# A change to a kernel

A Trainium2 kernel in Tile for eight cores. Each change is traced through the code before it is run; then its result is given, and at the end why.

## The inputs

From the reference program:

~~~python
D_MODEL = 1024
BATCH = 1
SEQ = 128
DEPTH = 2
DEC_BATCH = 1
DEC_SEQ = 256
PAST_LEN = 128
GRID_W = 64
N_ATTN_LAYERS = (DEPTH + 1) // 2
N_FOURIER_LAYERS = DEPTH // 2
HEAD_DIM = 64
ATTN_WIDTH = D_MODEL // 2
N_HEADS = ATTN_WIDTH // HEAD_DIM
N_KV_HEADS = N_HEADS // 4
KV_GROUPS = N_HEADS // N_KV_HEADS
KV_WIDTH = N_KV_HEADS * HEAD_DIM
WINDOW = 128
Q_BLOCK = 128
POOL_WINDOWS = (2, 4, 8, 16)
POOL_GROUPS = len(POOL_WINDOWS)
POOL_WIDTH = D_MODEL // 2
POOL_GROUP_DIM = POOL_WIDTH // POOL_GROUPS
MIX_IN_A = ATTN_WIDTH + 2 * KV_WIDTH + POOL_WIDTH
MIX_OUT_A = ATTN_WIDTH + POOL_WIDTH
FOURIER_GROUPS = 4
FOURIER_WIDTH = D_MODEL
FOURIER_GROUP_DIM = FOURIER_WIDTH // FOURIER_GROUPS
N_EXPERT_GROUPS = 4
EXPERTS_PER_GROUP = 4
N_EXPERTS = N_EXPERT_GROUPS * EXPERTS_PER_GROUP
TOP_K = 2
D_EXPERT = D_MODEL // 2
ROPE_THETA = 10000.0
EPS = 1e-6
NEG = -1e30
kernel_name = "hybrid_dit_window_pool_fourier_hmoe_step"
~~~

The reference program's inputs, by name, type and shape, before any split over the cores:

~~~text
x_prompt: bfloat16 [1, 128, 1024]
x_sample: bfloat16 [1, 256, 1024]
cache_k: bfloat16 [1, 1, 128, 2, 64]
cache_v: bfloat16 [1, 1, 128, 2, 64]
c: bfloat16 [1, 1024]
c_ctx: bfloat16 [1024]
ada_w: bfloat16 [2, 1024, 6144]
ada_b: bfloat16 [2, 6144]
norm_mix: bfloat16 [2, 1024]
norm_ffn: bfloat16 [2, 1024]
a_w_in: bfloat16 [1, 1024, 1280]
a_q_norm: bfloat16 [1, 64]
a_k_norm: bfloat16 [1, 64]
a_sink: bfloat16 [1, 8]
pool_w: bfloat16 [1, 4, 128, 128]
pool_scale: bfloat16 [1, 512]
a_w_out: bfloat16 [1, 1024, 1024]
f_w_in: bfloat16 [1, 1024, 1024]
f_w_out: bfloat16 [1, 1024, 1024]
router_g_w: bfloat16 [2, 1024, 4]
router_g_b: bfloat16 [2, 4]
router_e_w: bfloat16 [2, 1024, 16]
router_e_b: bfloat16 [2, 16]
moe_w1: bfloat16 [2, 16, 1024, 512]
moe_w3: bfloat16 [2, 16, 1024, 512]
moe_w2: bfloat16 [2, 16, 512, 1024]
~~~

## The kernel

This version passes the check below.

~~~python
import numpy as np
from contextlib import ExitStack
import ml_dtypes
import concourse.bass as bass
from concourse import mybir
from concourse.kernels.custom_comms import mesh
F32 = mybir.dt.float32
BF = mybir.dt.bfloat16
FH = mybir.dt.float16
ALU = mybir.AluOpType
ACT = mybir.ActivationFunctionType
AX = mybir.AxisListType
G8 = [list(range(8))]
CAP = 96
EIGHT = ("core_a", "core_b", "hbm")
def input_shard_spec():
    return {
        "c": (None, EIGHT),
        "c_ctx": (EIGHT,),
        "ada_w": (None, EIGHT, None),
        "cache_k": (None, None, None, "core_a", None),
        "cache_v": (None, None, None, "core_a", None),
        "a_sink": (None, EIGHT),
        "pool_w": (None, ("core_a", "core_b"), None, "hbm"),
        "pool_scale": (None, EIGHT),
        "f_w_in": (None, None, ("core_a", "core_b")),
        "moe_w1": (None, EIGHT, None, None),
        "moe_w3": (None, EIGHT, None, None),
        "moe_w2": (None, EIGHT, None, None),
    }
def _constants():
    f = {}
    bf, fh = ml_dtypes.bfloat16, np.float16
    eye = np.eye(128, dtype=np.float32)
    t = np.arange(256)
    band = np.where(np.abs(t[:, None] - t[None, :]) <= 128, 0.0, -1e30)
    band = band.reshape(2, 128, 256).transpose(1, 0, 2).reshape(128, 512)
    blk2 = np.zeros((128, 2), np.float32)
    blk2[:64, 0] = 1
    blk2[64:, 1] = 1
    f["kb"] = np.concatenate([eye, band, blk2], 1).astype(bf)
    fr = 10000.0 ** (-np.arange(16, dtype=np.float64) / 16)
    cos = np.zeros((128, 256))
    sin = np.zeros((128, 256))
    rot = np.zeros((128, 128))
    for p in range(128):
        d = p % 64
        pos = (t // 64) if d < 32 else (t % 64)
        i = d % 32
        a = pos * fr[i % 16]
        cos[p], sin[p] = np.cos(a), np.sin(a)
        if i < 16:
            rot[p + 16, p] = -1.0
        else:
            rot[p - 16, p] = 1.0
    f["rope"] = np.stack([cos, sin], 1).astype(np.float32)
    tri = (np.arange(128)[:, None] < np.arange(128)[None, :]).astype(np.float32)
    iota = np.tile(1000.0 + np.arange(128), (128, 1))
    f["kh"] = np.concatenate([eye, tri + 1000 * eye, iota, rot], 1).astype(fh)
    pool = []
    for w in (2, 4, 8, 16):
        def mat(T):
            n = np.arange(T)
            lo = np.clip(n - w // 2, 0, T)
            hi = np.clip(n + w // 2, 0, T)
            m = ((n[None, :] >= lo[:, None]) & (n[None, :] < hi[:, None])) / (hi - lo)[:, None]
            return (m - np.eye(T)).T
        ms = mat(256).reshape(2, 128, 256).transpose(1, 0, 2).reshape(128, 512)
        pool.append(np.concatenate([mat(128), ms], 1))
    f["pool"] = np.stack(pool).astype(fh)
    n = np.arange(256)
    an = 2 * np.pi * (np.outer(n, n) % 256) / 256
    cc, sc = np.cos(an) / 16, np.sin(an) / 16
    ch = []
    for h in range(2):
        m = np.concatenate([cc[:, h * 128 : h * 128 + 128], sc[:, h * 128 : h * 128 + 128]], 1)
        ch.append(m.reshape(2, 128, 256).transpose(1, 0, 2).reshape(128, 512))
    f["chan"] = np.stack(ch).astype(fh)
    a1 = 2 * np.pi * (np.outer(n[:128], n[:128]) % 128) / 128
    r1 = 1 / np.sqrt(128.0)
    pr = np.concatenate([np.cos(a1) * r1, -np.sin(a1) * r1], 1)
    sm = np.stack([cc, -sc], 0).reshape(2, 2, 128, 256).transpose(2, 0, 1, 3).reshape(128, 1024)
    f["dft"] = np.concatenate([pr, sm], 1).astype(fh)
    return f
def kernel(tc, ins, outs):
    nc = tc.nc
    C = {k: nc.inline_tensor(v, name="cst_" + k) for k, v in _constants().items()}
    pid = nc.sync.partition_id()
    with ExitStack() as st:
        sb = st.enter_context(tc.sbuf_pool(name="sb", bufs=1))
        wp = st.enter_context(tc.sbuf_pool(name="wp", bufs=2))
        ps = st.enter_context(tc.psum_pool(name="ps", bufs=7))
        psw = st.enter_context(tc.psum_pool(name="psw", bufs=1))
        st.enter_context(tc.manual_schedule(engines={mybir.EngineType.SP, mybir.EngineType.PE, mybir.EngineType.Pool}))
        _body(nc, tc, ins, outs, C, pid, sb, wp, ps, psw, st)
def _body(nc, tc, ins, outs, C, pid, sb, wp, ps, psw, st):
    V, S, P, T = nc.vector, nc.scalar, nc.gpsimd, nc.tensor
    dma = nc.sync.dma_start
    I32 = mybir.dt.int32
    early_cm = tc.sbuf_pool(name="early", bufs=1)
    scratch = [early_cm.__enter__()]
    def t_(name, shape, dt=F32, tag=None):
        return sb.tile(shape, dt, name=name, tag=tag or name)
    def e_(name, shape, dt=F32, tag=None):
        return scratch[0].tile(shape, dt, name=name, tag=tag or name)
    def w_(name, shape, dt=F32):
        return wp.tile(shape, dt, name=name)
    def bank(shape, dt=F32):
        return ps.tile(shape, dt, name="bk")
    def mm(out, lhsT, rhs, start=True, stop=True):
        T.matmul(out, lhsT, rhs, start=start, stop=stop)
    queue = []
    def after(i, j):
        tc.add_manual_dep(i.ins, j.ins.name, mybir.DependencyInfo(mybir.DependencyClass.Sync, mybir.DependencyReason.DATA), reason="pace")
    def bulk(out, in_):
        i = dma(out=out, in_=in_)
        if len(queue) >= 2:
            after(i, queue[-2])
        queue.append(i)
        return i
    xc = {"n": 0}
    def open_exchanges(outs_):
        if xc.get("cm"):
            xc["cm"].__exit__(None, None, None)
        xc["cm"] = tc.collective(replica_groups=G8, shared_outs=outs_, sems=len(outs_))
        xc["cc"] = xc["cm"].__enter__()
        xc["n"] = 0
    def bcast(out, in_, **kw):
        cc, sem = xc["cc"], xc["cc"].sems[xc["n"]]
        xc["n"] += 1
        cc.remote_dma_broadcast_einops(out, in_, remote_sem=sem, **kw)
        cc.wait_inc(sem, 16, acquire=[out])
    mhalf = t_("mhalf", [128, 8])
    P.memset(mhalf[:], -0.5)
    def rsq(out, in_, scale, shape, nm):
        m = t_("rq" + nm, shape)
        V.tensor_scalar(m[:], in_, scale, 1e-6, ALU.mult, ALU.add)
        n = 1
        for d in shape[1:]:
            n *= d
        P.tensor_tensor(out, m[:], mhalf[0 : shape[0], 0:n], ALU.pow)
    wm = t_("wm", [128, 512], FH)
    V.memset(wm[:], 0.0)
    wmb = psw.tile([128, 512], F32, name="wmb")
    def keep_warm(n):
        for _ in range(n):
            mm(wmb[:], wm[:, 0:128], wm[:])
    shr = t_("shr", [128, 1024], FH)
    strm = t_("strm", [128, 3, 128], FH)
    ones1 = t_("ones1", [128, 1], BF)
    onesh = t_("onesh", [128, 128], FH)
    one1 = t_("one1", [1, 48])
    rb = {"Gw": t_("Gw", [128, 3, 2, 128], FH), "acts": [t_("act%d" % e, [128, 4, 128], FH) for e in range(2)]}
    P.memset(shr[:], 0.0)
    P.memset(strm[:], 0.0)
    P.memset(strm[:, 0, 0:1], 1.0)
    P.memset(strm[:, 1:3, 1:2], 1.0)
    P.memset(ones1[:], 1.0)
    P.memset(onesh[:], 1.0)
    P.memset(one1[:], 1.0)
    P.memset(rb["Gw"][:], 0.0)
    for e in range(2):
        P.memset(rb["acts"][e][:], 0.0)
    mr = {(l, g): t_("mr%d%s" % (l, g), [128, 8, n]) for l, g, n in ((0, "a", 32), (0, "b", 64), (1, "c", 32), (1, "d", 64))}
    orecv = t_("orecv", [128, 8, 48], FH)
    frecv = t_("frecv", [128, 8, 48], FH)
    rall = t_("rall", [128, 3])
    kvall = t_("kvall", [128, 8, 128], BF)
    open_exchanges([mr[0, "a"][:], mr[0, "b"][:], orecv[:], kvall[:]])
    warm = t_("warm", [128, 2])
    V.memset(warm[:], 0.0)
    S.activation(warm[:], warm[:], ACT.Tanh)
    cT = t_("cT", [128, 2], BF)
    dma(out=cT[:, 0:1], in_=ins["c_ctx"][:].rearrange("(p a) -> p a", a=1))
    dma(out=cT[:, 1:2], in_=ins["c"][0].rearrange("(p a) -> p a", a=1))
    ada = {}
    ada[0, 0] = t_("ada00", [128, 3072], BF, "w1_10")
    ada[0, 1] = t_("ada01", [128, 3072], BF, "w3_10")
    dma(out=ada[0, 0][:, 0:2048], in_=ins["ada_w"][0, :, 0:2048])
    xt = e_("xt", [128, 3, 1024], BF)
    xs = ins["x_sample"][0].rearrange("(a p) d -> p a d", p=128)
    dma(out=xt[:, 1, :], in_=xs[:, 0])
    dma(out=xt[:, 2, :], in_=xs[:, 1])
    dma(out=xt[:, 0, :], in_=ins["x_prompt"][0])
    kh = t_("kh", [128, 512], FH)
    dma(out=kh[:], in_=C["kh"][:])
    idh, tri, iota, rot = (kh[:, 128 * i : 128 * i + 128] for i in range(4))
    rows = e_("rows", [128, 128], BF)
    dma(out=rows[0:96, :], in_=ins["ada_b"].rearrange("l (c p) -> (l c) p", p=128))
    dma(out=rows[96:112, :], in_=ins["norm_mix"].rearrange("l (c p) -> (l c) p", p=128))
    dma(out=rows[112:128, :], in_=ins["norm_ffn"].rearrange("l (c p) -> (l c) p", p=128))
    kb = t_("kb", [128, 642], BF)
    dma(out=kb[:], in_=C["kb"][:])
    idb, band, blk2 = kb[:, 0:128], kb[:, 128:640].rearrange("p (a b) -> p a b", a=2), kb[:, 640:642]
    win = ins["a_w_in"][0].rearrange("(k p) n -> p k n", p=128)
    wqk = e_("wqk", [128, 8, 128], BF)
    wvu = e_("wvu", [128, 8, 192], BF)
    wfirst = dma(out=wqk[:, :, 0:64], in_=win[:, :, bass.ds(pid * 64, 64)])
    dma(out=wqk[:, :, 64:128], in_=win[:, :, bass.ds((pid // 4) * 64 + 512, 64)])
    dma(out=wvu[:, :, 0:64], in_=win[:, :, bass.ds((pid // 4) * 64 + 640, 64)])
    dma(out=wvu[:, :, 64:192], in_=win[:, :, bass.ds((pid // 2) * 128 + 768, 128)])
    gq = t_("gq", [128, 1], BF)
    dma(out=gq[0:64, :], in_=ins["a_q_norm"][0].rearrange("(p a) -> p a", a=1))
    dma(out=gq[64:128, :], in_=ins["a_k_norm"][0].rearrange("(p a) -> p a", a=1))
    rope = e_("rope", [128, 2, 256])
    dma(out=rope[:], in_=C["rope"][:])
    for i in range(2):
        bulk(ada[0, 1][:, 1536 * i : 1536 * i + 1536], ins["ada_w"][0, :, 3072 + 1536 * i : 4608 + 1536 * i])
    dma(out=ada[0, 0][:, 2048:3072], in_=ins["ada_w"][0, :, 2048:3072])
    sink = t_("sink", [128, 1], BF)
    dma(out=sink[:], in_=ins["a_sink"][0:1, 0:1].to_broadcast([128, 1]))
    ckv = e_("ckv", [128, 2, 64], BF)
    dma(out=ckv[:, 0, :], in_=ins["cache_k"][0, 0, :, 0, :])
    dma(out=ckv[:, 1, :], in_=ins["cache_v"][0, 0, :, 0, :])
    poolm = e_("poolm", [128, 640], FH)
    dma(out=poolm[:], in_=C["pool"][bass.ds(pid // 2, 1)].rearrange("a p n -> (a p) n"))
    pw = e_("pw", [128, 64], BF)
    dma(out=pw[:], in_=ins["pool_w"][0, 0])
    osc = t_("osc", [128, 1], BF)
    V.memset(osc[0:64, :], 1.0)
    dma(out=osc[64:128, :], in_=ins["pool_scale"][0].rearrange("(p a) -> p a", a=1))
    xo = e_("xo", [48, 1024], BF)
    dma(out=xo[0:16, :], in_=ins["x_prompt"][0, bass.ds(pid * 16, 16), :])
    dma(out=xo[16:32, :], in_=ins["x_sample"][0, bass.ds(pid * 16, 16), :])
    dma(out=xo[32:48, :], in_=ins["x_sample"][0, bass.ds(pid * 16 + 128, 16), :])
    wr = [t_("wr%d" % l, [128, 8, 20], BF) for l in range(2)]
    br = [t_("br%d" % l, [1, 20], BF) for l in range(2)]
    def load_router(l):
        dma(out=wr[l][:, :, 0:4], in_=ins["router_g_w"][l].rearrange("(k p) n -> p k n", p=128))
        dma(out=wr[l][:, :, 4:20], in_=ins["router_e_w"][l].rearrange("(k p) n -> p k n", p=128))
        dma(out=br[l][:, 0:4], in_=ins["router_g_b"][l : l + 1])
        dma(out=br[l][:, 4:20], in_=ins["router_e_b"][l : l + 1])
    load_router(0)
    fwi = t_("fwi", [128, 8, 256], BF)
    bulk(fwi[:], ins["f_w_in"][0].rearrange("(k p) n -> p k n", p=128))
    chan = t_("chan", [128, 2, 256], FH)
    dma(out=chan[:], in_=C["chan"][bass.ds(pid % 2, 1)].rearrange("a p (c n) -> (a p) c n", c=2))
    fT = t_("fT", [128, 2, 1024], BF)
    wout = t_("wout", [128, 8, 1024], BF)
    for i in range(2):
        for h in range(2):
            bulk(wout[64 * i : 64 * i + 64, 4 * h : 4 * h + 4], ins["a_w_out"][0, 512 * i + 256 * h : 512 * i + 256 * h + 256].rearrange("(r p) n -> p r n", p=64))
    W1, W3, W2 = {}, {}, {}
    def load_w13(l, e):
        g = "%d%d" % {(1, 0): (0, 0), (1, 1): (1, 0)}.get((l, e), (l, e))
        W1[l, e] = t_("w1_%d%d" % (l, e), [128, 8, 512], BF, "w1_" + g)
        W3[l, e] = t_("w3_%d%d" % (l, e), [128, 8, 512], BF, "w3_" + g)
        for W, nm in ((W1, "moe_w1"), (W3, "moe_w3")):
            for h in range(2):
                bulk(W[l, e][:, 4 * h : 4 * h + 4, :], ins[nm][l, e, 512 * h : 512 * h + 512].rearrange("(k p) n -> p k n", p=128))
    def load_w2(l, e):
        g = "%d%d" % {(1, 0): (0, 0), (1, 1): (1, 0)}.get((l, e), (l, e))
        W2[l, e] = t_("w2_%d%d" % (l, e), [128, 4, 1024], BF, "w2_" + g)
        for h in range(2):
            bulk(W2[l, e][:, 2 * h : 2 * h + 2, :], ins["moe_w2"][l, e, 256 * h : 256 * h + 256].rearrange("(k p) n -> p k n", p=128))
    load_w13(0, 0)
    sl = t_("sl", [128, 2])
    th0 = t_("th0", [128, 2])
    sc = t_("sc", [128, 4], FH)
    S.activation(th0[:], cT[:], ACT.Tanh, scale=0.5)
    V.tensor_scalar(sl[:], cT[:], 0.5, None, ALU.mult)
    V.scalar_tensor_tensor(sl[:], th0[:], 1.0, sl[:], ALU.add, ALU.mult)
    V.tensor_copy(sc[:, 0:2], sl[:])
    V.tensor_tensor(sc[:, 2:4], sl[:], sc[:, 0:2], ALU.subtract)
    M = [t_("M%d" % l, [128, 48, 2]) for l in range(2)]
    rowT = t_("rowT", [128, 128])
    pend = {}
    def mods_mm(l, c0, n, tag):
        a = bank([128, n, 4])
        for i in range(n):
            q = (c0 + i) % 24
            w = ada[l, (c0 + i) // 24][:, q * 128 : q * 128 + 128]
            mm(a[:, i, :], w, sc[:])
        lo = t_("ml" + tag, [128, n, 2])
        snd = t_("ms" + tag, [128, n, 2])
        rcv = mr[l, tag]
        S.copy(lo[:], a[:, :, 2:4])
        return V.tensor_tensor(snd[:], a[:, :, 0:2], lo[:], ALU.add), rcv, snd
    def mods_send(l, c0, n, tag, done=None):
        i, rcv, snd = done or mods_mm(l, c0, n, tag)
        bcast(rcv[:], snd[:].rearrange("p n c -> p (n c)"), repeat="R p f -> S p R f")
        pend[tag] = (l, c0, n, rcv)
        return i
    def mods_recv(tag):
        l, c0, n, rcv = pend[tag]
        m = M[l][:, c0 : c0 + n, :]
        V.tensor_reduce(m.rearrange("p n c -> p (n c)"), rcv[:].rearrange("p r f -> p f r"), AX.X, ALU.add)
        V.tensor_tensor(m, m, rowT[:, 48 * l + c0 : 48 * l + c0 + n].unsqueeze(2).to_broadcast([128, n, 2]), ALU.add)
    def gs_of(l, v, row0, nm):
        g = t_(nm, [128, 8, 2])
        V.scalar_tensor_tensor(g[:], M[l][:, v * 8 : v * 8 + 8, :], 1.0, rowT[:, row0 : row0 + 8].unsqueeze(2).to_broadcast([128, 8, 2]), ALU.add, ALU.mult)
        return g
    def expand(src, nm, tag=None):
        e = t_(nm, [128, 8, 48], F32, tag)
        P.tensor_copy(e[:, :, 0:16], src[:, :, 0:1].to_broadcast([128, 8, 16]))
        P.tensor_copy(e[:, :, 16:48], src[:, :, 1:2].to_broadcast([128, 8, 32]))
        return e
    snd_a = mods_send(0, 0, 16, "a")
    after(wfirst, snd_a)
    keep_warm(7)
    rps = bank([128, 128], BF)
    T.transpose(rps[:], rows[:], idb)
    S.copy(rowT[:], rps[:])
    keep_warm(3)
    ssx = t_("ssx", [128, 3])
    junk = e_("junk", [128, 1024], BF, "h0")
    junk2 = e_("junk2", [128, 1024], BF)
    rsx = t_("rsx", [128, 3])
    xn = e_("xn", [128, 3, 1024], FH)
    xnT = e_("xnT", [128, 8, 384], FH)
    for i in (1, 2, 0):
        if i == 2:
            V.scalar_tensor_tensor(junk2[:], xt[:, i, :], 1.0, xt[:, i, :], ALU.mult, ALU.mult, accum_out=ssx[:, i : i + 1])
        else:
            S.activation(junk[:], xt[:, i, :], ACT.Square, accum_out=ssx[:, i : i + 1])
        rsq(rsx[:, i : i + 1], ssx[:, i : i + 1], 1.0 / 1024, [128, 1], "x%d" % i)
        V.tensor_scalar(xn[:, i, :], xt[:, i, :], rsx[:, i : i + 1], None, ALU.mult)
        b = bank([128, 8, 128], FH)
        for k in range(8):
            T.transpose(b[:, k, :], xn[:, i, k * 128 : k * 128 + 128], idh)
        S.copy(xnT[:, 0:4, i * 128 : i * 128 + 128], b[:, 0:4])
        V.tensor_copy(xnT[:, 4:8, i * 128 : i * 128 + 128], b[:, 4:8])
    idf = t_("idf", [128, 128])
    P.tensor_copy(idf[:], idh)
    gf = t_("gf", [128, 1])
    P.tensor_scalar(gf[0:64, :], gq[0:64, :], 0.125, None, ALU.mult)
    P.tensor_copy(gf[64:128, :], gq[64:128, :])
    mods_recv("a")
    gs0 = gs_of(0, 1, 96, "gs0")
    h0 = e_("h0", [128, 8, 384], FH)
    for k in range(8):
        for c, a, b in ((0, 0, 128), (1, 128, 384)):
            o, i_, g, m = h0[:, k, a:b], xnT[:, k, a:b], gs0[:, k, c : c + 1], M[0][:, k, c : c + 1]
            if c == 0 and k % 2:
                P.tensor_scalar(o, i_, g, m, ALU.mult, ALU.add)
            elif c == 1 and k % 2:
                S.activation(o, i_, ACT.Identity, scale=g, bias=m)
            else:
                V.tensor_scalar(o, i_, g, m, ALU.mult, ALU.add)
    z = bank([128, 384])
    for k in range(8):
        mm(z[:], wqk[:, k, :], h0[:, k, :], k == 0, k == 7)
    sq = e_("sq", [128, 384], BF)
    S.activation(sq[:], z[:], ACT.Square)
    zg = e_("zg", [128, 384])
    V.tensor_scalar(zg[:], z[:], gf[:], None, ALU.mult)
    vu = e_("vu", [128, 3, 192], FH)
    ss = bank([128, 3, 2])
    def vu_tile(i):
        b = bank([128, 192])
        for k in range(8):
            mm(b[:], h0[:, k, i * 128 : i * 128 + 128], wvu[:, k, :], k == 0, k == 7)
        S.copy(vu[:, i, :], b[:])
    vu_tile(0)
    for i in range(3):
        mm(ss[:, i, :], sq[:, i * 128 : i * 128 + 128], blk2)
    rz = e_("rz", [128, 3, 2])
    rsq(rz[:].rearrange("p a b -> p (a b)"), ss[:].rearrange("p a b -> p (a b)"), 1.0 / 64, [128, 6], "z")
    vu_tile(1)
    vu_tile(2)
    rzx = e_("rzx", [128, 3, 2, 64])
    V.tensor_copy(rzx[:], rz[:].unsqueeze(3).to_broadcast([128, 3, 2, 64]))
    rzb = bank([128, 384])
    for i in range(3):
        mm(rzb[:, i * 128 : i * 128 + 128], rzx[:, i].rearrange("p a b -> p (a b)"), idf[:])
    zn = e_("zn", [128, 384], FH)
    V.tensor_tensor(zn[:], zg[:], rzb[:], ALU.mult)
    ckT = e_("ckT", [64, 128], BF)
    b = bank([64, 128], BF)
    T.transpose(b[:], ckv[:, 0, :], idb)
    S.copy(ckT[:], b[:])
    pb = bank([128, 384])
    mm(pb[:, 0:128], vu[:, 0, 64:192], poolm[:, 0:128])
    mm(pb[:, 128:384], vu[:, 1, 64:192], poolm[:, 128:384], True, False)
    mm(pb[:, 128:384], vu[:, 2, 64:192], poolm[:, 384:640], False, True)
    pooled = e_("pooled", [128, 384], FH)
    S.copy(pooled[:], pb[:])
    rp = bank([128, 256])
    mm(rp[:], rot, zn[:, 128:384])
    qkp = e_("qkp", [64, 2, 384], FH)
    V.tensor_copy(qkp[:, 0, 0:128], zn[0:64, 0:128])
    V.tensor_copy(qkp[:, 1, 0:128], zn[64:128, 0:128])
    t1 = e_("t1", [128, 256])
    t2 = e_("t2", [128, 256])
    V.tensor_tensor(t1[:], zn[:, 128:384], rope[:, 0, :], ALU.mult)
    V.tensor_tensor(t2[:], rp[:], rope[:, 1, :], ALU.mult)
    V.tensor_tensor(qkp[:, 0, 128:384], t1[0:64], t2[0:64], ALU.add)
    V.tensor_tensor(qkp[:, 1, 128:384], t1[64:128], t2[64:128], ALU.add)
    snk = t_("snk", [128, 1])
    P.tensor_copy(snk[:], sink[:])
    oscf = t_("oscf", [128, 1])
    P.tensor_copy(oscf[:], osc[:])
    mods_send(0, 16, 32, "b")
    ob = bank([128, 384])
    sco, pes, dgs = [], [], []
    for i in range(3):
        q = qkp[:, 0, i * 128 : i * 128 + 128]
        n = 128 if i == 0 else 384
        s = bank([128, n])
        if i == 0:
            mm(s[:], q, qkp[:, 1, 0:128])
        else:
            mm(s[:, 0:256], q, qkp[:, 1, 128:384], True, False)
            mm(s[:, 0:256], idb, band[:, i - 1, :], False, True)
            mm(s[:, 256:384], q, ckT[:])
        sco.append(s)
    mm(ob[64:128, :], pw[:], pooled[:])
    pT = e_("pT", [128, 3, 384], FH)
    for i in range(3):
        n = 128 if i == 0 else 384
        s = sco[i]
        m = e_("m%d" % i, [128, 1])
        V.tensor_reduce(m[:], s[:], AX.X, ALU.max)
        nm = e_("nm%d" % i, [128, 1])
        V.tensor_scalar(nm[:], m[:], snk[:], -1.0, ALU.max, ALU.mult)
        pe = e_("pe%d" % i, [128, 384], FH)
        den = e_("den%d" % i, [128, 1])
        esk = e_("esk%d" % i, [128, 1])
        S.activation(esk[:], snk[:], ACT.Exp, bias=nm[:])
        S.activation(pe[:, 0:n], s[:], ACT.Exp, bias=nm[:], accum_out=den[:])
        V.tensor_tensor(den[:], den[:], esk[:], ALU.add)
        V.reciprocal(den[:], den[:])
        dg = e_("dg%d" % i, [128, 128], FH)
        V.tensor_scalar(dg[:], idh, den[:], None, ALU.mult)
        pes.append(pe)
        dgs.append(dg)
    pbk = []
    for i in range(3):
        n = 128 if i == 0 else 384
        b = bank([128, 384])
        for j in range(n // 128):
            mm(b[:, j * 128 : j * 128 + 128], pes[i][:, j * 128 : j * 128 + 128], dgs[i][:])
        (S.copy if i == 2 else V.tensor_copy)(pT[:, i, 0:n], b[:, 0:n])
    for i in range(3):
        o = ob[0:64, i * 128 : i * 128 + 128]
        if i == 0:
            mm(o, vu[:, 0, 0:64], pT[:, 0, 0:128])
        else:
            mm(o, vu[:, 1, 0:64], pT[:, i, 0:128], True, False)
            mm(o, vu[:, 2, 0:64], pT[:, i, 128:256], False, False)
            mm(o, ckv[:, 1, :], pT[:, i, 256:384], False, True)
    osend = e_("osend", [128, 8, 48], FH)
    V.tensor_scalar(osend[:].rearrange("p s (j t) -> p s j t", j=3), ob[:].rearrange("p (j s t) -> p s j t", j=3, s=8), oscf[:], None, ALU.mult)
    bcast(orecv[:], osend[:], rearrange="R p S f -> S p R f")
    mods_recv("b")
    kvs = t_("kvs", [128, 128], BF)
    b = bank([128, 64], FH)
    T.transpose(b[:], qkp[:, 1, 0:128], idh[0:64, 0:64])
    S.copy(kvs[:, 0:64], b[:])
    S.copy(kvs[:, 64:128], vu[:, 0, 0:64])
    bcast(kvall[:], kvs[:], repeat="R p f -> S p R f")
    xT = t_("xT", [128, 8, 48])
    b = bank([128, 8, 48], BF)
    for k in range(8):
        T.transpose(b[:, k, :], xo[:, k * 128 : k * 128 + 128], idb[0:48, 0:48])
    S.copy(xT[:], b[:])
    for g in range(4):
        b = bank([128, 2, 256], BF)
        for i in range(2):
            for c in range(2):
                T.transpose(b[:, c, i * 128 : i * 128 + 128], fwi[:, 2 * g + i, c * 128 : c * 128 + 128], idb)
        S.copy(fT[:, :, g * 256 : g * 256 + 256], b[:])
    gate = [None, None]
    GS, SH, G5 = [None, None], [None, None], [None, None]
    cL = [None, None]
    gate[0] = expand(M[0][:, 16:24, :], "gate0")
    wrf = [t_("wrf%d" % l, [128, 8, 20]) for l in range(2)]
    brf = [t_("brf%d" % l, [1, 20]) for l in range(2)]
    sh16 = [t_("sh16%d" % l, [128, 8, 2], FH) for l in range(2)]
    SHx = [None, None]
    def ffn_prep(l):
        SHx[l] = expand(M[l][:, 24:32, :], "SHx%d" % l, "SHx")
        P.tensor_copy(sh16[l][:], M[l][:, 24:32, :])
    def router_prep(l):
        P.tensor_copy(wrf[l][:], wr[l][:])
        P.tensor_copy(brf[l][:], br[l][:])
    def ffn_consts(l):
        b = bank([48, 20])
        mm(b[:], one1[:], brf[l][:], True, False)
        for k in range(8):
            mm(b[:], SHx[l][:, k, :], wrf[l][:, k, :], False, k == 7)
        cL[l] = t_("cL%d" % l, [48, 20])
        S.copy(cL[l][:], b[:])
    def shift_rows(l):
        b = bank([2, 1024], FH)
        for k in range(8):
            T.transpose(b[:, k * 128 : k * 128 + 128], sh16[l][:, k, :], idh)
        S.copy(shr[0:2, :], b[:])
    HV = (slice(0, 4), slice(4, 8))
    def proj(src, w):
        out = []
        for s in HV:
            o = bank([128, 4, 48])
            for j in range(4):
                for r in range(8):
                    jj = s.start + j
                    mm(o[:, j, :], w[:, r, jj * 128 : jj * 128 + 128], src[:, r, :], r == 0, r == 7)
            out.append((s, o[:]))
        return out
    def resid(x, s, pp, g, o):
        t = w_("rs", [128, 4, 48])
        V.tensor_tensor(t[:], pp, g[:, s, :], ALU.mult)
        V.tensor_tensor(o[:, s, :], t[:], x[:, s, :], ALU.add)
    def advance(x, p, g, gs, nm):
        o = t_("x" + nm, [128, 8, 48])
        a16 = t_("a16" + nm, [128, 8, 48], FH, "a16")
        q = w_("nsq", [128, 8, 48], BF)
        for s, pp in p:
            resid(x, s, pp, g, o)
            V.tensor_tensor(a16[:, s, :], o[:, s, :], gs[:, s, :], ALU.mult)
            S.activation(q[:, s, :], o[:, s, :], ACT.Square)
        return o, a16, q
    def stats_sum(q):
        b = bank([48, 1])
        for k in range(8):
            mm(b[:], q[:, k, :], ones1[:], k == 0, k == 7)
        return b
    def stats(b, nm):
        r = t_("r" + nm, [48, 1])
        rsq(r[:], b[:], 1.0 / 1024, [48, 1], nm)
        return r
    pr = proj(orecv, wout)
    ffn_prep(0)
    router_prep(0)
    GS[0] = expand(gs_of(0, 4, 112, "gsf0"), "GS0")
    ffn_consts(0)
    x1 = advance(xT, pr, gate[0], GS[0], "1")
    gates = [None, None]
    def moe(l, front, wait, mid, late):
        x, a16, q = front
        a = t_("a%d" % l, [128, 8, 48], F32, "a")
        hn, cr, ch, yr = rb["hn"], rb["cr"], rb["ch"], rb["yr"]
        hs = e_("hs", [48, 1024], FH)
        tb = []
        for s in HV:
            b = bank([48, 512], FH)
            for k in range(4):
                T.transpose(b[:, k * 128 : k * 128 + 128], a16[:, s.start + k, :], idh)
            tb.append(b)
            V.tensor_tensor(a[:, s, :], x[:, s, :], GS[l][:, s, :], ALU.mult)
        sb_ = stats_sum(q)
        lg = bank([48, 20])
        for k in range(8):
            mm(lg[:], a[:, k, :], wrf[l][:, k, :], k == 0, k == 7)
        S.copy(hs[:, 0:512], tb[0][:])
        V.tensor_copy(hs[:, 512:1024], tb[1][:])
        bcast(hn[:], hs[:], repeat="R (j p) f -> S (R p) j f", sizes={"p": 16})
        r = stats(sb_, "f%d" % l)
        shift_rows(l)
        L = w_("rL", [48, 20])
        V.scalar_tensor_tensor(L[:], lg[:], r[:], cL[l][:], ALU.mult, ALU.add)
        gm = w_("rgm", [48, 1])
        V.tensor_reduce(gm[:], L[:, 0:4], AX.X, ALU.max)
        pen = w_("rpen", [48, 4])
        V.tensor_scalar(pen[:], L[:, 0:4], gm[:], -1.0, ALU.is_ge, ALU.add)
        lm = w_("rlm", [48, 4, 4])
        V.scalar_tensor_tensor(lm[:], pen[:].unsqueeze(2).to_broadcast([48, 4, 4]), 1e30, L[:, 4:20].rearrange("p (a b) -> p a b", a=4), ALU.mult, ALU.add)
        t8 = w_("rt8", [48, 8])
        lf = lm[:].rearrange("p a b -> p (a b)")
        V.max(t8[:], lf)
        msk = w_("msk", [48, 8, 2])
        P.tensor_copy(msk[:, :, 0:1], r[:].unsqueeze(1).to_broadcast([48, 8, 1]))
        gates[l] = V.tensor_scalar(msk[:].bitcast(FH)[:, :, 2:4], lf.rearrange("p (s e) -> p s e", e=2), t8[:, 1:2], None, ALU.is_ge)
        bcast(cr[:], msk[:].rearrange("p s e -> p (s e)"), rearrange="R (j p) (S e) -> S (R p) j e", sizes={"p": 16, "e": 2})
        nm1 = w_("rnm", [48, 1])
        V.tensor_scalar(nm1[:], t8[:, 0:1], -1.0, None, ALU.mult)
        ngm = w_("rngm", [48, 1])
        V.tensor_scalar(ngm[:], gm[:], -1.0, None, ALU.mult)
        e = w_("re", [48, 16])
        S.activation(e[:], lf, ACT.Exp, bias=nm1[:])
        eg = w_("reg", [48, 4])
        gsum = w_("rgs", [48, 1])
        S.activation(eg[:], L[:, 0:4], ACT.Exp, bias=ngm[:], accum_out=gsum[:])
        es = w_("res", [48, 16])
        ssum = w_("rss", [48, 1])
        V.scalar_tensor_tensor(es[:], lf, t8[:, 1:2], e[:], ALU.is_ge, ALU.mult, accum_out=ssum[:])
        V.tensor_tensor(ssum[:], ssum[:], gsum[:], ALU.mult)
        V.reciprocal(ssum[:], ssum[:])
        comb = w_("rcomb", [48, 16])
        V.tensor_scalar(comb[:], es[:], ssum[:], 0.5, ALU.mult, ALU.mult)
        bcast(ch[:], comb[:], rearrange="R (j p) (S e) -> S (R p) j e", sizes={"p": 16, "e": 2})
        if wait:
            wait()
            keep_warm(3)
        else:
            keep_warm(6)
        mask = [cr[:, j].bitcast(FH)[:, 2:4] for j in range(3)]
        rk = bank([128, 8])
        for j in range(3):
            mm(rk[:, 2 * j : 2 * j + 2], tri, mask[j], j == 0, False)
            for jj in range(j):
                mm(rk[:, 2 * j : 2 * j + 2], onesh[:], mask[jj], False, False)
        for j in range(3):
            mm(rk[:, 6:8], onesh[:], mask[j], False, j == 2)
        pos = rk
        posx = w_("posx", [128, 6])
        cnt = w_("cnt", [128, 1], I32)
        pk = posx
        def keep_positions():
            V.tensor_copy(pk[:], rk[:, 0:6])
            V.tensor_reduce(cnt[:], rk[:, 6:8], AX.X, ALU.max)
        G = e_("G", [128, 3, 2, CAP], FH)
        Gw, acts = rb["Gw"], rb["acts"]
        GT = e_("GT", [128, 2, 384], FH)
        Sm = e_("Sm", [128, 2 * CAP], FH)
        hsel = e_("hsel", [128, 8, 2 * CAP], FH)
        y = e_("y", [128, 2, 1024], FH)
        ysb = e_("ys", [128, 2, 8, 4, 48], FH)
        ys = [ysb[:, i] for i in range(2)]
        def experts(rnd, pos):
            sm = bank([128, 2 * CAP])
            sel = [bank([128, 2, 2 * CAP]) for _ in range(4)]
            for j in range(3):
                for e in range(2):
                    c = 2 * j + e
                    V.tensor_scalar(G[:, j, e, :], iota[:, 0:CAP], pos[:, c : c + 1], cr[:, j, 0:1], ALU.is_equal, ALU.mult)
                g = G[:, j].rearrange("p a b -> p (a b)")
                mm(sm[:], strm[:, j, :], g, j == 0, j == 2)
                for k in range(8):
                    mm(sel[k // 2][:, k % 2, :], hn[:, j, k * 128 : k * 128 + 128], g, j == 0 and k % 2 == 0, False)
            if rnd == 0:
                keep_positions()
            V.tensor_scalar(Sm[:], sm[:], 0.0, None, ALU.is_gt)
            for kk in range(4):
                b = sel[kk]
                for k2 in range(2):
                    k = 2 * kk + k2
                    mm(b[:, k2, :], shr[:, k * 128 : k * 128 + 128], Sm[:], False, k2 == 1)
                (V.tensor_copy if kk % 2 else S.copy)(hsel[:, 2 * kk : 2 * kk + 2, :], b[:])
            if rnd == 0:
                G5[l] = expand(M[l][:, 40:48, :], "G5%d" % l)
            for j in range(3):
                for e in range(2):
                    c = 2 * j + e
                    P.tensor_scalar(Gw[:, j, e, 0:CAP], iota[:, 0:CAP], pk[:, c : c + 1], ch[:, j, e : e + 1], ALU.is_equal, ALU.mult)
            for e in range(2):
                p1 = [bank([128, 2, CAP]) for _ in range(2)]
                p3 = [bank([128, 2, CAP]) for _ in range(2)]
                for f in range(4):
                    for W, p in ((W1, p1), (W3, p3)):
                        for k in range(8):
                            mm(p[f // 2][:, f % 2, :], W[l, e][:, k, f * 128 : f * 128 + 128], hsel[:, k, e * CAP : e * CAP + CAP], k == 0, k == 7)
                if rnd == 0 and l == 0 and e == 1:
                    mods_send(1, 0, 16, "c")
                for h in range(2):
                    th = w_("th", [128, 2, CAP])
                    S.activation(th[:], p1[h][:], ACT.Tanh, scale=0.5)
                    u = w_("u", [128, 2, CAP])
                    V.scalar_tensor_tensor(u[:], th[:], 1.0, p1[h][:], ALU.add, ALU.mult)
                    V.tensor_tensor(acts[e][:, 2 * h : 2 * h + 2, 0:CAP], u[:], p3[h][:], ALU.mult)
            for e in range(2):
                b = bank([128, 3, 128], FH)
                for j in range(3):
                    T.transpose(b[:, j, :], Gw[:, j, e, :], idh)
                S.copy(GT[:, e, :].rearrange("s (r j p) -> s r j p", r=8, j=3), b[:].rearrange("s j (r p) -> s r j p", r=8))
            if rnd == 0 and mid:
                mid()
            for e in range(2):
                for h in range(2):
                    b = bank([128, 512])
                    for f in range(4):
                        mm(b[:], acts[e][:, f, :], W2[l, e][:, f, 512 * h : 512 * h + 512], f == 0, f == 3)
                    (V.tensor_copy if h else S.copy)(y[:, e, 512 * h : 512 * h + 512], b[:])
            for k in range(8):
                b = bank([128, 384])
                for e in range(2):
                    mm(b[:], y[:, e, k * 128 : k * 128 + 128], GT[:, e, :], e == 0, e == 1)
                o = ys[k // 4][:, :, k % 4, :]
                bb = b[:].rearrange("p (r t) -> p r t", r=8)
                if rnd:
                    V.tensor_tensor(o, bb, o, ALU.add)
                else:
                    (V.tensor_copy if k % 2 else S.copy)(o, bb)
        experts(0, rk)
        n_max = nc.values_load(cnt[0:1, 0:1], min_val=0, max_val=384)
        with tc.If(n_max > CAP):
            for rnd in range(1, 384 // CAP):
                V.tensor_scalar(posx[:], posx[:], -float(CAP), None, ALU.add)
                experts(rnd, posx)
        for i in range(2):
            bcast(yr[i][:].rearrange("p r k t -> p r (k t)"), ys[i].rearrange("p r k t -> p r (k t)"), rearrange="R p S f -> S p R f")
        if late:
            late()
        out = []
        for i in range(2):
            o = bank([128, 4, 48])
            for q in range(8):
                mm(o[:], idh, yr[i][:, q], q == 0, q == 7)
            out.append((slice(4 * i, 4 * i + 4), o[:]))
        return out
    early_cm.__exit__(None, None, None)
    scratch[0] = st.enter_context(tc.sbuf_pool(name="late", bufs=1, reuse_waits="tile"))
    def moe_buffers():
        rb["hn"] = e_("hn", [128, 3, 1024], FH)
        rb["cr"] = t_("cr", [128, 3, 2])
        rb["yr"] = [e_("yr%d" % i, [128, 8, 4, 48], FH) for i in range(2)]
        rb["ch"] = t_("ch", [128, 3, 2])
        return [rb["hn"][:], rb["cr"][:], rb["ch"][:], rb["yr"][0][:], rb["yr"][1][:]]
    hm = e_("hm", [128, 8, 8, 48], FH)
    open_exchanges(moe_buffers() + [mr[1, "c"][:], mr[1, "d"][:], hm[:], rall[:], frecv[:]])
    dft = e_("dft", [128, 1280], FH)
    held = len(queue) + 1
    load_w13(0, 1)
    ada[1, 0] = t_("ada10", [128, 3072], BF, "w1_10")
    ada[1, 1] = t_("ada11", [128, 3072], BF, "w3_10")
    load_w2(0, 0)
    bulk(ada[1, 0][:, 0:2048], ins["ada_w"][1, :, 0:2048])
    load_w2(0, 1)
    load_router(1)
    dma(out=dft[:], in_=C["dft"][:])
    bulk(ada[1, 0][:, 2048:3072], ins["ada_w"][1, :, 2048:3072])
    for h in range(2):
        bulk(ada[1, 1][:, 1536 * h : 1536 * h + 1536], ins["ada_w"][1, :, 3072 + 1536 * h : 4608 + 1536 * h])
    fwo = t_("fwo", [128, 8, 1024], BF, "wout")
    for h in range(4):
        bulk(fwo[:, 2 * h : 2 * h + 2], ins["f_w_out"][0, 256 * h : 256 * h + 256].rearrange("(r p) n -> p r n", p=128))
    L1 = {}
    shb = []
    def wait0():
        for i in range(2):
            after(queue[held + i], gates[0])
        AB = L1["AB"] = e_("AB", [128, 8, 256], FH)
        for g in range(4):
            b = bank([128, 2, 256])
            for i in range(2):
                k = 2 * g + i
                for c in range(2):
                    mm(b[:, i, :], fT[:, c, k * 128 : k * 128 + 128], chan[:, c, :], c == 0, c == 1)
            if g % 2:
                after(V.tensor_copy(AB[:, 2 * g : 2 * g + 2, :], b[:]), gates[0])
            else:
                S.copy(AB[:, 2 * g : 2 * g + 2, :], b[:])
    def mid0():
        rc = mr[1, "c"]
        mt = e_("mt", [128, 4, 32])
        mc = M[1][:, 0:16, :]
        mf = mc.rearrange("p n c -> p (n c)")
        P.tensor_tensor(mt[:], rc[:, 0:4], rc[:, 4:8], ALU.add)
        P.tensor_tensor(mt[:, 0:2], mt[:, 0:2], mt[:, 2:4], ALU.add)
        P.tensor_tensor(mf, mt[:, 0], mt[:, 1], ALU.add)
        P.tensor_tensor(mc, mc, rowT[:, 48:64].unsqueeze(2).to_broadcast([128, 16, 2]), ALU.add)
        gs = L1["gs"] = t_("gsm", [128, 8, 2])
        P.tensor_scalar(gs[:], M[1][:, 8:16, :], 1.0, None, ALU.add)
        P.tensor_tensor(gs[:], gs[:], rowT[:, 104:112].unsqueeze(2).to_broadcast([128, 8, 2]), ALU.mult)
        for c in range(2):
            shb.append(e_("shb%d" % c, [128, 8, 128], FH))
            P.tensor_copy(shb[c][:], M[1][:, 0:8, c : c + 1].to_broadcast([128, 8, 128]))
        L1["GS"] = expand(L1["gs"], "GSm")
    def const_pq():
        cPQ = L1["cPQ"] = e_("cPQ", [128, 2, 256], FH)
        for c in range(2):
            b = bank([128, 256])
            for k in range(8):
                mm(b[:], shb[c][:, k, :], L1["AB"][:, k, :], k == 0, k == 7)
            S.copy(cPQ[:, c, :], b[:])
    def late0():
        keep_warm(3)
    y = moe(0, x1, wait0, mid0, late0)
    load_w13(1, 0)
    load_w2(1, 0)
    for h in range(2):
        dma(out=outs[2][0, 0, :, h, :], in_=kvall[:, 4 * h, 0:64])
        dma(out=outs[3][0, 0, :, h, :], in_=kvall[:, 4 * h, 64:128])
    AB = L1["AB"]
    x2, a16, q = advance(x1[0], y, G5[0], L1["GS"], "2")
    md = mods_mm(1, 16, 32, "d")
    bcast(hm[:].rearrange("p r k t -> p r (k t)"), a16[:].rearrange("p k t -> p (k t)"), repeat="R p f -> S p R f")
    r = stats(stats_sum(q), "m")
    bcast(rall[:].unsqueeze(2), r[:], repeat="R (j p) f -> S (R p) j f", sizes={"p": 16})
    const_pq()
    mods_send(1, 16, 32, "d", md)
    load_w13(1, 1)
    load_w2(1, 1)
    cPQ = L1["cPQ"]
    router_prep(1)
    fb = bank([128, 384])
    def dft_mm(src, first):
        for n, (c, kt) in enumerate(((0, 0), (1, 0), (0, 1), (1, 1))):
            o = 256 + c * 512 + kt * 256
            mm(fb[:, 128:384], src[1 + kt][:, c * 128 : c * 128 + 128], dft[:, o : o + 256], first and n == 0, False)
        mm(fb[:, 0:128], src[0][:, 0:128], dft[:, 0:128], False, False)
        mm(fb[:, 0:128], src[0][:, 128:256], dft[:, 128:256], False, not first)
    dft_mm([cPQ[:, 0, :], cPQ[:, 1, :], cPQ[:, 1, :]], True)
    hc = e_("hc", [128, 8, 384], FH, "ys")
    pq = [bank([128, 256]) for _ in range(3)]
    for k in range(8):
        (S.copy if k % 3 == 2 else V.tensor_copy)(hc[:, k].rearrange("p (j r t) -> p j r t", j=3, r=8), hm[:, :, k].rearrange("p r (j t) -> p j r t", j=3))
        for i in range(3):
            mm(pq[i][:], hc[:, k, i * 128 : i * 128 + 128], AB[:, k, :], k == 0, k == 7)
    PQ = e_("PQ", [128, 3, 256], FH)
    V.tensor_scalar(PQ[:, 1, :], pq[1][:], rall[:, 1:2], None, ALU.mult)
    S.activation(PQ[:, 2, :], pq[2][:], ACT.Identity, scale=rall[:, 2:3])
    V.tensor_scalar(PQ[:, 0, :], pq[0][:], rall[:, 0:1], None, ALU.mult)
    dft_mm([PQ[:, i, :] for i in range(3)], False)
    fsend = e_("fsend", [128, 8, 48], FH)
    for s, cp in zip(HV, (V.tensor_copy, S.copy)):
        cp(fsend[:, s, :].rearrange("p s (j t) -> p s j t", j=3), fb[:].rearrange("p (j s t) -> p s j t", j=3, s=8)[:, s])
    bcast(frecv[:], fsend[:], rearrange="R p S f -> S p R f")
    mods_recv("d")
    gate[1] = expand(M[1][:, 16:24, :], "gate1", "gate0")
    GS[1] = expand(gs_of(1, 4, 120, "gsf1"), "GS1", "GS0")
    ffn_prep(1)
    fall = e_("fall", [128, 2, 3, 512], BF, "hm")
    open_exchanges(moe_buffers() + [fall[:, 0], fall[:, 1]])
    keep_warm(6)
    pr = proj(frecv, fwo)
    ffn_consts(1)
    x3 = advance(x2, pr, gate[1], GS[1], "3")
    y = moe(1, x3, None, None, None)
    x4 = t_("x4", [128, 8, 48], BF)
    for h in range(2):
        resid(x3[0], y[h][0], y[h][1], G5[1], x4)
        b = bank([48, 512], BF)
        for k in range(4):
            T.transpose(b[:, k * 128 : k * 128 + 128], x4[:, 4 * h + k, :], idb)
        fin = e_("fin%d" % h, [48, 512], BF)
        S.copy(fin[:, 0:256], b[:, 0:256])
        V.tensor_copy(fin[:, 256:512], b[:, 256:512])
        bcast(fall[:, h], fin[:], repeat="R (j p) f -> S (R p) j f", sizes={"p": 16})
        dma(out=outs[0][0][:, 512 * h : 512 * h + 512], in_=fall[:, h, 0])
        dma(out=outs[1][0][:, 512 * h : 512 * h + 512].rearrange("(j q) d -> q j d", q=128), in_=fall[:, h, 1:3])
    xc["cm"].__exit__(None, None, None)
~~~

## The check

Each version is built for the chip and then run in the instruction-level simulator with its race detector on. The run must end, and the outputs must be finite and agree with the reference within bounds. A version can fail by a data race, a semaphore race, a deadlock, NaN or inf, wrong values, a read of memory that it has not written, or a refusal by the build. The simulator fills memory that was never written with NaN and refuses most reads of bytes that still belong to an earlier tile. Tile gives a tile its slot at its first write; tiles of one tag take their slots in the order in which the code first writes them, while other ready work may be reordered; a deadlock over slots is found when the kernel is built.

## Change 1, to the kernel above

~~~diff
--- before.py
+++ after.py
@@ -486,6 +486,7 @@
         for k in range(8):
             T.transpose(b[:, k * 128 : k * 128 + 128], sh16[l][:, k, :], idh)
         S.copy(shr[0:2, :], b[:])
+    gates = {}
     HV = (slice(0, 4), slice(4, 8))
     def proj(src, w):
         out = []
@@ -507,8 +508,8 @@
         q = w_("nsq", [128, 8, 48], BF)
         for s, pp in p:
             resid(x, s, pp, g, o)
-            V.tensor_tensor(a16[:, s, :], o[:, s, :], gs[:, s, :], ALU.mult)
-            S.activation(q[:, s, :], o[:, s, :], ACT.Square)
+            gates["a16"] = V.tensor_tensor(a16[:, s, :], o[:, s, :], gs[:, s, :], ALU.mult)
+            gates["q"] = S.activation(q[:, s, :], o[:, s, :], ACT.Square)
         return o, a16, q
     def stats_sum(q):
         b = bank([48, 1])
@@ -525,24 +526,22 @@
     GS[0] = expand(gs_of(0, 4, 112, "gsf0"), "GS0")
     ffn_consts(0)
     x1 = advance(xT, pr, gate[0], GS[0], "1")
-    gates = [None, None]
     def moe(l, front, wait, mid, late):
         x, a16, q = front
         a = t_("a%d" % l, [128, 8, 48], F32, "a")
         hn, cr, ch, yr = rb["hn"], rb["cr"], rb["ch"], rb["yr"]
         hs = e_("hs", [48, 1024], FH)
-        tb = []
-        for s in HV:
-            b = bank([48, 512], FH)
+        tb = [bank([48, 512], FH) for _ in HV]
+        for n, s in enumerate(HV):
+            if n:
+                sb_ = stats_sum(q)
             for k in range(4):
-                T.transpose(b[:, k * 128 : k * 128 + 128], a16[:, s.start + k, :], idh)
-            tb.append(b)
+                T.transpose(tb[n][:, k * 128 : k * 128 + 128], a16[:, s.start + k, :], idh)
             V.tensor_tensor(a[:, s, :], x[:, s, :], GS[l][:, s, :], ALU.mult)
-        sb_ = stats_sum(q)
         lg = bank([48, 20])
         for k in range(8):
             mm(lg[:], a[:, k, :], wrf[l][:, k, :], k == 0, k == 7)
-        S.copy(hs[:, 0:512], tb[0][:])
+        after(S.copy(hs[:, 0:512], tb[0][:]), gates["q"])
         V.tensor_copy(hs[:, 512:1024], tb[1][:])
         bcast(hn[:], hs[:], repeat="R (j p) f -> S (R p) j f", sizes={"p": 16})
         r = stats(sb_, "f%d" % l)
@@ -670,7 +669,7 @@
                 if rnd:
                     V.tensor_tensor(o, bb, o, ALU.add)
                 else:
-                    (V.tensor_copy if k % 2 else S.copy)(o, bb)
+                    gates["ys"] = (V.tensor_copy if k % 2 else S.copy)(o, bb)
         experts(0, rk)
         n_max = nc.values_load(cnt[0:1, 0:1], min_val=0, max_val=384)
         with tc.If(n_max > CAP):
@@ -712,6 +711,7 @@
     for h in range(2):
         bulk(ada[1, 1][:, 1536 * h : 1536 * h + 1536], ins["ada_w"][1, :, 3072 + 1536 * h : 4608 + 1536 * h])
     fwo = t_("fwo", [128, 8, 1024], BF, "wout")
+    held_fwo = len(queue)
     for h in range(4):
         bulk(fwo[:, 2 * h : 2 * h + 2], ins["f_w_out"][0, 256 * h : 256 * h + 256].rearrange("(r p) n -> p r n", p=128))
     L1 = {}
@@ -754,8 +754,9 @@
                 mm(b[:], shb[c][:, k, :], L1["AB"][:, k, :], k == 0, k == 7)
             S.copy(cPQ[:, c, :], b[:])
     def late0():
-        keep_warm(3)
+        keep_warm(1)
     y = moe(0, x1, wait0, mid0, late0)
+    after(queue[held_fwo + 1], gates["ys"])
     load_w13(1, 0)
     load_w2(1, 0)
     for h in range(2):
@@ -763,6 +764,7 @@
         dma(out=outs[3][0, 0, :, h, :], in_=kvall[:, 4 * h, 64:128])
     AB = L1["AB"]
     x2, a16, q = advance(x1[0], y, G5[0], L1["GS"], "2")
+    after(queue[held_fwo + 3], gates["a16"])
     md = mods_mm(1, 16, 32, "d")
     bcast(hm[:].rearrange("p r k t -> p r (k t)"), a16[:].rearrange("p k t -> p (k t)"), repeat="R p f -> S p R f")
     r = stats(stats_sum(q), "m")
@@ -770,6 +772,7 @@
     const_pq()
     mods_send(1, 16, 32, "d", md)
     load_w13(1, 1)
+    held_last = len(queue) - 2
     load_w2(1, 1)
     cPQ = L1["cPQ"]
     router_prep(1)
@@ -807,6 +810,7 @@
     ffn_consts(1)
     x3 = advance(x2, pr, gate[1], GS[1], "3")
     y = moe(1, x3, None, None, None)
+    after(queue[held_last], gates[1])
     x4 = t_("x4", [128, 8, 48], BF)
     for h in range(2):
         resid(x3[0], y[h][0], y[h][1], G5[1], x4)
~~~

### Trace

1. The diff, in order.
- `gates = {}` moves ahead of `advance`, and the list `[None, None]` goes.
- `advance` stores its last a16 product and its last Square under `gates["a16"]` and `gates["q"]`.
- `moe` requests both `tb` banks first and runs `stats_sum(q)` between the two transpose groups (tag `bk`, 7 slots).
- The first `hs` copy gains an edge from `gates["q"]`.
- Round 0 of `experts` stores `gates["ys"]`.
- `held_fwo = len(queue)` is taken before the four fwo loads.
- `late0` warms with 1 matmul instead of 3.
- Three edges are added: fwo load 1 after ys, fwo load 3 after a16, and `queue[held_last]` after `gates[1]`.

2. Names. `gates[l] = V.tensor_scalar(...)` writes keys 0 and 1 in a dict. `wait0` reads `gates[0]` inside `moe(0)`, after that line. `gates["q"]` is first read in `moe(0)`, after `advance(xT, ..., "1")`; in `moe(1)` it holds the Square of advance "3". `gates["a16"]` is read right after advance "2", so it holds that layer's product for half 1. `gates["ys"]` is set only in the `else` of `if rnd`, so it is the k=7 `V.tensor_copy` of round 0 and never an instruction inside the `If`. No key is missing.

3. The `tb` banks. Does early `tile()` alter slots? A slot comes at first write. The first-write order is now tb[0], sb_, tb[1], lg, against tb[0], tb[1], sb_, lg. Four `bk` tiles are live at most here, plus the two proj banks until `resid` reads them: 6 of 7. tb[0] needs the a16 half 0 product. `stats_sum` needs all eight q columns, hence both `resid` halves, and neither half needs a bank that tb[0] or sb_ holds. `sb_` is assigned at n=1, ahead of `stats(sb_, ...)`. Each chain has its own tile, and two live tiles never share a bank, so the start matmul of sb_ cannot clear bits belonging to tb[0]. This closes.

4. PE order. PE is manual: transposes 0–3, eight matmuls on q, transposes 4–7, then lg. Could PE wait on q while q waits on PE? q comes from `o`, which comes from `pp`, the proj banks issued earlier on PE. It does not wait on tb. lg needs `a`, from x and GS, all earlier. No cycle.

5. The edge on `S.copy(hs[:, 0:512])`. Both ends are on ScalarE, which is outside the manual list. The Square needs only `o`, so it can run first; the copy has no successor that the Square needs. An ordering edge removes no data wait. Closed.

6. Queue indices. `held_fwo` is the index of fwo load 0, so +1 is load 1 (k 2–3) and +3 is load 3 (k 6–7). `load_w13(1, 1)` appends W1h0, W1h1, W3h0, W3h1, so `len(queue) - 2` is W3h0. All exist. The pacing edges remain: load i waits on load i−2.

7. Fwo load 1 after ys. SP is manual, so everything behind load 1 on SP waits for round 0 of `moe(0)`. What does ys need from SP? W1, W3 and W2 of (0,0) and (0,1), which are written before fwo. The ada10 and ada11 loads and the layer 1 router also precede it; `mods_send(1, 0, 16, "c")` reads columns 0–2047 of ada10, loaded earlier. The loads held by `gates[0]` are earlier still, and that mask needs only lg, r and `cL[0]`. Printed SP work after load 1 is loads 2 and 3, then work after `moe(0)`.

8. Does a `bcast` issue on SP? If it did, hn, cr and ch of `moe(0)` would sit behind load 1 and ys could not complete. The issuing engine is inside `remote_dma_broadcast_einops`, whose lines are left out. No printed line puts it on SP, so the verdict cannot rest on that.

9. Fwo load 3 after a16 of advance "2". The chain is a16 ← `resid` ← y banks ← yr exchanges ← ys, with `n_max = nc.values_load(...)` and `tc.If(n_max > CAP)` written between. Load 3 stands before that `If` in SP's order, while a16 stands after it. Must SP pass the `If` before the others go on? The body of `experts` for rnd ≥ 1 holds V, S, P and T work only: `mods_send`, `mid` and `expand` are under `rnd == 0`, and there is no `dma` in it. The Trainium skill says each engine has its own program counter and synchronises only through semaphores, so a late SP need not stop the others. If the `If` as a unit also occupies SP's order, a cycle load 3 → If → a16 → load 3 would arise. The printed lines do not show which; this remains a real risk and not a finding.

10. Reads after load 3. fwo is read by `proj(frecv, fwo)`, far after a16. SP then issues W1, W3 and W2 of (1,0), the kvall outputs, and (1,1). Does anything on the path to a16 need them? G5[0] comes from M[0], L1["GS"] from mr "c"; neither comes from these loads. `mods_mm(1, 16, 32, "d")` reads ada10 from column 2048 and ada11, loaded before fwo. These tiles share w1_10 and w3_10 with the (1,1) weights, which still wait for those reads. No cycle here.

11. W3h0 of (1,1) after `gates[1]`. SP behind it has W3h1, W2(1,1) and the final output DMAs. `gates[1]` needs x3, hence frecv, proj with fwo, the layer 1 router and `ffn_consts(1)`: every load is ahead on SP. W1 of (1,1) is also ahead. The readers of W3[1,1] are in `experts`, after the mask on the path. This `gates[1]` precedes the second `If`, so no crossing occurs. The third `open_exchanges` lies between; its ready signals are not printed, and whether SP sends them cannot be read here.

12. Data. Each `after` only delays a load, so a reader still waits for its own bytes; fwo's slot was wout's, read by the first proj before. `keep_warm(1)` writes wmb, which nothing reads. No new shape, dtype or tile appears, and space is unchanged.

13. Weighing. No value, race or slot fault follows from the printed lines. The riskiest access is fwo load 3, held by an instruction beyond an `If`; what closes it is that the `If` body contains no SP work and a16 needs no later SP load. The remaining danger is a deadlock if the `If` or an exchange does occupy SP. The forecast is a pass.

Verdict before the run: it passes the check (chance of passing: 66 in 100).

### Result

The version deadlocked.

~~~text
concourse.bass_interp.DeadlockException: Deadlock detected!
Core 0, ins I-744, InstDMACopy from kernel.py::116 deadlocked waiting for instruction I-2098, InstTensorTensor from kernel.py::511 to complete in instruction I-744
Core 0, ins I-1201, InstTensorLoad from kernel.py::674 deadlocked waiting for instruction I-744, InstDMACopy from kernel.py::116 to start in instruction I-1201
Core 0, ins I-1204, InstRegisterAlu from kernel.py::674 deadlocked waiting for instruction I-1201, InstTensorLoad from kernel.py::674 to start in instruction I-1204
Core 0, ins I-1206, InstRegisterAlu from kernel.py::674 deadlocked waiting for instruction I-1201, InstTensorLoad from kernel.py::674 to start in instruction I-1206
Core 0, ins I-1210, BassTileConditionalBlock from kernel.py::675 deadlo
~~~

## Trying a fix

Step 9 found this cycle as a risk. Fwo load 3, `I-744`, waits for a16 (`I-2098`, line 511); `values_load` (`I-1201`, line 674), before the `If` at 675, waits for `I-744` to start. Load 3 must be issued after `moe(0)`; gating it on ys would drop the a16 hold.

~~~diff
--- before.py
+++ after.py
@@ -713,5 +713,5 @@
     fwo = t_("fwo", [128, 8, 1024], BF, "wout")
     held_fwo = len(queue)
-    for h in range(4):
+    for h in range(3):
         bulk(fwo[:, 2 * h : 2 * h + 2], ins["f_w_out"][0, 256 * h : 256 * h + 256].rearrange("(r p) n -> p r n", p=128))
     L1 = {}
@@ -758,4 +758,5 @@
     y = moe(0, x1, wait0, mid0, late0)
     after(queue[held_fwo + 1], gates["ys"])
+    bulk(fwo[:, 6:8], ins["f_w_out"][0, 768:1024].rearrange("(r p) n -> p r n", p=128))
     load_w13(1, 0)
     load_w2(1, 0)
~~~

SP now passes `values_load` and the `If` before load 3, and nothing that a16 needs stands behind that load. It is still entry `held_fwo + 3` of the queue, so indices and pacing keep their meaning; all eight row groups of fwo are loaded before `proj(frecv, fwo)`, and space is unchanged. The remaining risk is the hold on `gates[1]`, if the third `open_exchanges` needs SP behind it; its issuing engine is not printed. Chance of passing: 85 in 100.

The patched version passed the check.

The run confirms that moving load 3 behind `moe(0)` cures the fault. The ys, a16 and `gates[1]` holds stay, with none closing a cycle, and no part of the change is given up. The patched version was not run on a chip. "Load 3 must be issued after `moe(0)`" is too strict: it has to follow `values_load` and the `If`, so `late0` is another place in the written order.

## Why change 1 failed

SP is in `manual_schedule`, so its instructions keep the written order. A load there may wait for a later instruction only if nothing leading to that instruction stands behind the load on SP. `values_load` names no engine, but the message has its `I-1201` wait for `I-744` to start, which is the written order of one queue, so that register load stands behind load 3 on SP. `yr` and then a16 come after its `If`. Before the change, load 3 also preceded `values_load`, but was paced only by earlier loads.

On a chip. The build stops while the instructions are being ordered, so no program exists and nothing reaches a chip.

The trace in hindsight. Step 9 reached the very cycle, "load 3 → If → a16 → load 3", then left it as "a real risk and not a finding". It searched the body of the `If` for SP work and did not test the line above it, `n_max = nc.values_load(...)`, which it had quoted. With no engine named, that line had to be tested as an SP instruction behind the held load.

Step 7 carries the same omission: "Printed SP work after load 1 is loads 2 and 3, then work after `moe(0)`" leaves out the register load. Load 1's own edge still closes no cycle through it, because ys is written before `values_load`; that edge remains in the patched version.

Step 13 closed the risk with "the `If` body contains no SP work", which does not answer it. Independent program counters do not help when a dependency ties the engines to one register load or block. Step 11 also leaves the `values_load` of `moe(1)` out of the SP work behind W3h0. Its conclusion stands, because `gates[1]` is written before that line, and that edge too remains in the patched version.

Step 12 says "Each `after` only delays a load". That is false of the edge on the first `hs` copy, which delays a ScalarE copy; step 5 had judged that edge rightly, and it plays no part in the fault.

To carry over. When a manual dependency holds a DMA on a manually ordered queue until a later instruction, check whether a `values_load` or `tc.If` stands between the two. If the register load also runs on that queue and the later instruction waits for it or for its block, the edge closes a cycle. The same holds for any other instruction behind the DMA on that queue that the later instruction needs.
